# A change to a kernel

A Trainium2 kernel in Tile for eight cores. Each change is traced through the code before it is run; then its result is given, and at the end why.

## The inputs

From the reference program:

~~~python
D_MODEL = 1024
BATCH = 1
SEQ = 256
DEPTH = 2
PLE_DIM = 256
MIX_WIDTH = D_MODEL
RET_HEAD_DIM = 128
RET_HEADS = (MIX_WIDTH // 2) // RET_HEAD_DIM
RET_WIDTH = RET_HEADS * RET_HEAD_DIM
MOBA_HEAD_DIM = 128
MOBA_HEADS = (MIX_WIDTH - RET_WIDTH) // MOBA_HEAD_DIM
MOBA_WIDTH = MOBA_HEADS * MOBA_HEAD_DIM
SPLIT_SIZES = [RET_WIDTH] * 4 + [MOBA_WIDTH] * 4
IN_WIDTH = sum(SPLIT_SIZES)
RET_CHUNK = 128
MOBA_BLOCK = 256
MOBA_TOPK = 3
MOBA_Q_CHUNK = 64
N_BUCKETS = 32
MAX_DISTANCE = 2048
ROPE_THETA = 10000.0
EPS = 1e-6
NEG_INF = -1e30
kernel_name = "hymba_retention_moba_hybrid"
_drawn_inputs = setup_float32
def setup_float32(seed: int = 0) -> dict:
    key = jax.random.key(0)
    ks = jax.random.split(key, 12)
    f = jnp.float32
    nrm = jax.random.normal
    return {
        "x": nrm(ks[0], (BATCH, SEQ, D_MODEL), f),
        "p": nrm(ks[1], (DEPTH, BATCH, SEQ, PLE_DIM), f),
        "norm_g": 1.0 + 0.02 * nrm(ks[2], (DEPTH, D_MODEL), f),
        "w_in": nrm(ks[3], (DEPTH, D_MODEL, IN_WIDTH), f) * D_MODEL ** -0.5,
        "ret_norm_g": 1.0 + 0.02 * nrm(ks[4], (DEPTH, RET_WIDTH), f),
        "q_norm_g": 1.0 + 0.02 * nrm(ks[5], (DEPTH, MOBA_HEAD_DIM), f),
        "k_norm_g": 1.0 + 0.02 * nrm(ks[6], (DEPTH, MOBA_HEAD_DIM), f),
        "rel_bias": 0.5 * nrm(ks[7], (N_BUCKETS, MOBA_HEADS), f),
        "w_out": nrm(ks[8], (DEPTH, MIX_WIDTH, D_MODEL), f) * MIX_WIDTH ** -0.5,
        "w_ple": nrm(ks[9], (DEPTH, PLE_DIM, D_MODEL), f) * PLE_DIM ** -0.5,
        "ple_norm_g": 1.0 + 0.02 * nrm(ks[10], (DEPTH, D_MODEL), f),
        "w_ple_gate": nrm(ks[11], (DEPTH, D_MODEL, D_MODEL), f) * D_MODEL ** -0.5,
    }
def setup_float32(seed=0):
    import zlib
    import numpy as np
    out = dict(_drawn_inputs(seed))
    spreads = {}
    factors = {'ret_norm_g': 5.927,
     'q_norm_g': 8.0,
     'k_norm_g': 8.0,
     'ple_norm_g': 4.621,
     'rel_bias': 5.015}
    for name, (base, spread) in spreads.items():
        noise = np.random.default_rng([zlib.crc32(name.encode()), seed]).standard_normal(out[name].shape)
        drawn = base * np.exp(spread * noise) if base else spread * noise
        out[name] = __import__('jax').numpy.asarray(drawn.astype(out[name].dtype))
    for name, factor in factors.items():
        out[name] = (out[name] * factor).astype(out[name].dtype)
    return out
def setup_inputs():
    return {k: jnp.asarray(v).astype(jnp.bfloat16) for k, v in setup_float32(0).items()}
~~~

## The kernel

This version passes the check below. Parts that the changes do not touch are left out, as marked.

~~~python
import contextlib
import math
import ml_dtypes
import numpy as np
import concourse.bass as bass
from concourse import mybir
BF = mybir.dt.bfloat16
F32 = mybir.dt.float32
I32 = mybir.dt.int32
AF = mybir.ActivationFunctionType
OP = mybir.AluOpType
GROUPS = [list(range(8))]
EPS = 1e-6
S = 256
ALL = ("core_a", "core_b", "hbm")
DM = 1024
def input_shard_spec():
    return {
        "w_in": (None, None, "core_a"),
        "rel_bias": (None, ("core_b", "hbm")),
        "ret_norm_g": (None, ("core_b", "hbm")),
        "w_out": (None, None, ALL),
        "w_ple_gate": (None, None, ALL),
        "w_ple": (None, None, ALL),
        "ple_norm_g": (None, ALL),
    }
NCOL = 24
F_TAB = NCOL + 128 + 256
def core_tables():
    tab = np.zeros((8, 128, F_TAB), np.float32)
# ... lines 31 to 35 left out
    sin = np.sin(ang).astype(np.float32)
    tri = (np.arange(128)[:, None] <= np.arange(128)[None, :]).astype(np.float32)
    rd = math.sqrt(128.0)
    i = np.arange(128)
    for c in range(8):
        moba = c >= 4
        f = 1.0 if moba else 0.0
        log_g = math.log1p(-(2.0 ** (-5.0 - (c % 4))))
        for t in range(2):
            n = t * 128 + i
            if moba:
                tab[c, :, 2 * t] = EPS * rd
                tab[c, :, 2 * t + 1] = EPS * rd
            else:
                tab[c, :, 2 * t] = rd * np.exp(-2.0 * n * log_g)
                tab[c, :, 2 * t + 1] = rd * np.exp(2.0 * n * log_g)
        tab[c, :, 4] = f
        tab[c, :, 5] = 1.0 - f
        tab[c, :, 6] = f * rd / 128.0
        tab[c, :, 7] = 0.5 * f
        tab[c, :, 8] = (1.0 - f) / 128.0
        tab[c, :, 9] = (1.0 - f) * EPS
        tab[c, :, 10] = -(1.0 - f) / 128.0
        tab[c, :, 12] = 0.5 * (1.0 - f)
        for j in range(4):
            tab[c, :, 16 + j] = (i % 4 == j)
        tab[c, :, NCOL:NCOL + 128] = (1.0 - f) * tri
        for t in range(2):
            o = NCOL + 128 + t * 128
            if not moba:
                tab[c, :, o:o + 64] = cos[t * 128:(t + 1) * 128]
                tab[c, :, o + 64:o + 128] = sin[t * 128:(t + 1) * 128]
    return tab
def bucket_onehot():
    oh = np.zeros((33, 384), np.float32)
    for k in range(384):
        dist = 255 - k
        if dist < 0:
            oh[32, k] = 1.0
        elif dist < 16:
            oh[dist, k] = 1.0
        else:
            v = np.float32(np.log(np.float32(dist) / np.float32(16))) / np.float32(math.log(2048 / 16)) * np.float32(16)
            oh[min(31, 16 + int(v)), k] = 1.0
    return oh
LAT = {
    ("P", "A"): 0.2, ("P", "V"): 0.2, ("P", "G"): 0.2,
    ("V", "P"): 0.17, ("V", "A"): 0.12, ("V", "G"): 0.155, ("V", "V"): 0.06,
    ("A", "P"): 0.19, ("A", "V"): 0.035, ("A", "G"): 0.155,
    ("G", "P"): 0.15, ("G", "V"): 0.07, ("G", "A"): 0.08,
}
class Plan:
    def __init__(self, nbanks=8):
        self.ops, self.lastw, self.readers = [], {}, {}
        self.nbanks = nbanks
    def add(self, eng, cost, reads, writes, fn, q=0.0, net=False, bias=0.0):
        r, w = reads.split(), writes.split()
        preds = set()
        for n in r + w:
            if n in self.lastw:
                preds.add(self.lastw[n])
        for n in w:
            preds.update(self.readers.get(n, ()))
        i = len(self.ops)
        for n in w:
            self.lastw[n] = i
            self.readers[n] = []
        for n in r:
            if n not in w:
                self.readers.setdefault(n, []).append(i)
        self.ops.append(dict(eng=eng, cost=cost, preds=preds, fn=fn, q=q, net=net, bias=bias,
                             banks=[n for n in dict.fromkeys(r + w) if n[0] == "#"]))
    def run(self, banks):
        ops = self.ops
# ... lines 110 to 114 left out
        def tail(o):
            if not o["q"]:
                return o["cost"]
            return o["cost"] + o["q"] + (0.6 if o["net"] else 2.1)
# ... lines 119 to 137 left out
        def est(i):
            o = ops[i]
            t = te.get(o["eng"], 0.0)
            for p in o["preds"]:
                t = max(t, done[p] + (0.0 if ops[p]["q"] else LAT.get((ops[p]["eng"], o["eng"]), 0.0)))
            need = [b for b in o["banks"] if b not in held]
            if need:
                if len(need) > len(free):
                    return None
                t = max(t, sorted(free)[len(need) - 1][0] + 0.1)
            return t
        while ready:
# ... lines 150 to 168 left out
            else:
                done[i] = te[eng]
            for b in o["banks"]:
                if uses[b] == 0:
                    free.append((te[eng], held.pop(b)))
                    o.setdefault("rel", []).append(b)
            o["map"] = None
            order.append(i)
            for s_ in succ[i]:
# ... lines 178 to 180 left out
        self.start, self.done, self.order = start, done, order
        free = [(0.0, k) for k in range(self.nbanks)]
        left = {}
        for o in ops:
            for b in o["banks"]:
                left[b] = left.get(b, 0) + 1
        cur = {}
        for i in order:
            o = ops[i]
            for b in o["banks"]:
                if b not in cur:
                    free.sort()
                    cur[b] = free.pop(0)[1]
                left[b] -= 1
            o["fn"]({b: banks[cur[b]] for b in o["banks"]})
            for b in o["banks"]:
                if left[b] == 0:
                    free.append((start[i] + o["cost"], cur.pop(b)))
def kernel(tc, ins, outs):
    nc = tc.nc
    out = outs[0]
    x, p, w_in = ins["x"], ins["p"], ins["w_in"]
    v, a, g, pe, sp = nc.vector, nc.scalar, nc.gpsimd, nc.tensor, nc.sync
    tabs = core_tables()
    tabs_d = nc.inline_tensor(np.ascontiguousarray(tabs[:, :, 0:NCOL]).reshape(8 * 128, NCOL), name="core_tabs")
    mask_d = nc.inline_tensor(np.ascontiguousarray(tabs[:, :, NCOL:NCOL + 128]).astype(ml_dtypes.bfloat16).reshape(8 * 128, 128), name="core_mask")
    rope_d = nc.inline_tensor(np.ascontiguousarray(tabs[:, :, NCOL + 128:]).reshape(8 * 128, 256), name="core_rope")
    oh_d = nc.inline_tensor(bucket_onehot().astype(ml_dtypes.bfloat16), name="bucket_oh")
    id_d = nc.inline_tensor(np.eye(128).astype(ml_dtypes.bfloat16), name="ident_c")
    idf_d = nc.inline_tensor(np.eye(128).astype(np.float32), name="identf_c")
    with contextlib.ExitStack() as st:
        cp = st.enter_context(tc.sbuf_pool(name="const", bufs=1))
        dr = st.enter_context(tc.tile_pool(name="dram", bufs=1, space=bass.MemoryType.DRAM))
        ps = st.enter_context(tc.psum_pool(name="ps", bufs=1))
        banks = [ps.tile([128, 512], F32, name=f"bank{k}") for k in range(8)]
        def T(shape, dt, name):
            return cp.tile(shape, dt, name=name)
        x_sb = [T([128, DM], BF, f"x_sb{t}") for t in range(2)]
        wqk = [[T([128, 4, 2, 128], BF, f"wqk{l}{h}") for h in range(2)] for l in range(2)]
        wvz = [[T([128, 4, 2, 128], BF, f"wvz{l}{h}") for h in range(2)] for l in range(2)]
# ... lines 221 to 223 left out
        tab = T([128, NCOL], F32, "tab")
        mask = T([128, 128], BF, "mask")
        rope = T([128, 256], F32, "rope")
        ident = T([128, 128], BF, "ident")
# ... lines 228 to 230 left out
        vrow = T([16, 128], BF, "vrow")
# ... lines 232 to 238 left out
        mhalf = T([128, 4], F32, "mhalf")
        warm = T([128, 1], F32, "warm")
        f_c = tab[:, 4:5]
        nf_c = tab[:, 5:6]
        LT = [(l, t) for l in range(2) for t in range(2)]
        D = {}
# ... lines 245 to 259 left out
        cc = st.enter_context(tc.collective(replica_groups=GROUPS, shared_outs=outs_, sems=len(outs_)))
        sems = list(cc.sems)
        st.enter_context(tc.manual_schedule())
        L = Plan()
        add = L.add
        def bf(bank, n):
            return bank[:].bitcast(BF)[:, 0:n]
        def gather(name, l, t, rows=False):
            def fn(B):
                o, i = D[name + "A", l, t], D[name + "s", l, t]
                sem = sems.pop(0)
                n = cc.remote_dma_broadcast_einops(
                    o[:], i[:], remote_sem=sem, repeat="R p f -> S (R p) f" if rows else "R p f -> S p R f")
                cc.wait_inc(sem, n, acquire=[o[:]])
            add("G", 0.06, f"{name}s{l}{t}", f"{name}A{l}{t} sent_{name}{l}{t}", fn, q=0.02 if rows else 0.73, net=True)
        def dma(eng, q, reads, writes, o, i):
            e = {"S": sp, "A": a}[eng]
            add(eng, 0.45 if eng == "S" else 0.6, reads, writes, lambda B: e.dma_start(out=o, in_=i), q=q)
        reg = {}
        def get_pid(B):
            reg["pid"] = sp.partition_id()
            reg["hoff"] = (reg["pid"] % 4) * 128
        def ddma(q, writes, o, fi, reads=""):
            add("S", 0.46, "pid " + reads, writes, lambda B: sp.dma_start(out=o, in_=fi()), q=q)
        def load_win(l, dst, nm, j0, h, j):
            src = w_in[l].rearrange("(k q) (j c) -> q k j c", q=128, j=4)
            ddma(0.73, f"{nm}{l}{h}{j}", dst[l][h][:, :, j, :],
                 lambda: src[:, 4 * h:4 * h + 4, j0 + j, bass.ds(reg["hoff"], 128)])
        def load_sq(name, dst, nm, l, h):
            src = ins[name][l].rearrange("(k q) c -> q k c", q=128)
            dma("S", 0.73, "", f"{nm}{l}{h}", dst[l][:, 4 * h:4 * h + 4, :], src[:, 4 * h:4 * h + 4, :])
        def flat(ap):
            return ap.rearrange("l c -> (l c)").unsqueeze(0)
        add("V", 0.05, "", "rb1", lambda B: v.memset(rb[32:33, :], -1e30))
        add("V", 0.14, "", "ones", lambda B: v.memset(ones[:], 1.0))
        add("V", 0.14, "", "onesf", lambda B: v.memset(onesf[:], 1.0))
        add("V", 0.05, "", "warm", lambda B: v.memset(warm[:], 0.0))
        add("G", 0.05, "", "mhalf", lambda B: g.memset(mhalf[:], -0.5))
        dma("A", 0.18, "", "ident", ident[:], id_d[:, :])
        dma("A", 0.03, "", "vrow", vrow[:], ins["norm_g"][:, :].rearrange("l (k c) -> (l k) c", c=128))
        dma("A", 0.76, "", "x1", x_sb[1][:], x[0, 128:256, :])
        add("A", 1.4, "warm", "warm", lambda B: a.activation(warm[:], warm[:], AF.Exp), bias=60.0)
        dma("S", 0.76, "", "x0", x_sb[0][:], x[0, 0:128, :])
        add("S", 0.95, "", "pid", get_pid, bias=60.0)
        for h in range(2):
            for j in range(2):
                load_win(0, wqk, "wqk", 0, h, j)
        ddma(0.07, "tab", tab[:], lambda: tabs_d[bass.ds(reg["pid"] * 128, 128), :])
        ddma(0.364, "rope", rope[:], lambda: rope_d[bass.ds(reg["pid"] * 128, 128), :])
        dma("A", 0.02, "", "rb0", rb[0:32, :], ins["rel_bias"][:, :])
        dma("A", 0.07, "", "oh", oh[:], oh_d[:, :])
        dma("A", 0.01, "", "rows1a", rows1[0:1, 0:256], flat(ins["q_norm_g"][:, :]))
        dma("A", 0.01, "", "rows1b", rows1[0:1, 256:512], flat(ins["k_norm_g"][:, :]))
        dma("S", 0.01, "", "rows2a", rows2[0:1, 0:256], flat(ins["ret_norm_g"][:, :]))
        dma("S", 0.01, "", "rows2b", rows2[0:1, 256:512], flat(ins["ple_norm_g"][:, :]))
        for h in range(2):
            for j in range(2):
                load_win(0, wvz, "wvz", 2, h, j)
        ddma(0.18, "mask", mask[:], lambda: mask_d[bass.ds(reg["pid"] * 128, 128), :])
        ddma(0.01, "grow", grow[:], lambda: ins["norm_g"][1:2, bass.ds(reg["pid"] * 128, 128)])
        for h in range(2):
            load_sq("w_out", wo, "wo", 0, h)
# ... lines 322 to 330 left out
        add("V", 0.08, "#gT", "gT", lambda B: v.tensor_copy(gT[:], bf(B["#gT"], 16)))
# ... lines 332 to 334 left out
        def emit_xt(t):
            for hf in range(2):
                nm = f"#xt{t}{hf}"
                def tr(B, hf=hf, nm=nm):
                    for k in range(4):
                        c = (4 * hf + k) * 128
                        pe.transpose(bf(B[nm], 512)[:, k * 128:(k + 1) * 128], x_sb[t][:, c:c + 128], ident[:])
                def ev(B, hf=hf, nm=nm):
                    v.tensor_tensor(
                        xT[t][:, 4 * hf:4 * hf + 4, :], bf(B[nm], 512).rearrange("q (k c) -> q k c", k=4),
                        gT[:, 4 * hf:4 * hf + 4].unsqueeze(2).to_broadcast([128, 4, 128]), OP.mult)
# ... lines 346 to 350 left out
        tb = T([128, 256], F32, "tb")
        bsb = T([128, 384], F32, "bsb")
        rbB = T([33, 128], BF, "rbB")
        bdr = dr.tile([128 * 384], F32, name="bdr")
        add("V", 0.13, "rb0 rb1", "rbB", lambda B: v.tensor_copy(rbB[:], rb[:, 0:1].to_broadcast([33, 128])))
# ... lines 356 to 362 left out
        add("V", 0.66, "#grp tab", "gqk", lambda B: v.tensor_scalar(gqk[:], B["#grp"][:], f_c, None, OP.mult))
        def cs(t, i):
            o = t * 128 + i * 64
            return rope[:, o:o + 64]
        def emit_ce(l, t, eng):
            e = {"V": v, "G": g}[eng]
            for h in range(2):
                o = 256 * h + 128 * l
                add(eng, 0.2 if eng == "V" else 0.41, "gqk rope", f"ce{l}{t}{h}", lambda B, h=h, o=o: e.tensor_tensor(
                    Ce[l][t][:, h, :].rearrange("q (a c) -> q a c", a=2), gqk[:, o:o + 128].rearrange("q (a c) -> q a c", a=2),
                    cs(t, 0).unsqueeze(1).to_broadcast([128, 2, 64]), OP.add))
# ... lines 374 to 378 left out
        xe = [[T([128, 128], F32, f"xe{l}{t}") for t in range(2)] for l in range(2)]
        e05 = [[T([128, 128], F32, f"e05{l}{t}") for t in range(2)] for l in range(2)]
        gown = T([128, 1], F32, "gown")
        add("P", 0.43, "rows2a rows2b ones", "#grp2", lambda B: pe.matmul(B["#grp2"][:], ones[0:1, :], rows2[:], start=True, stop=True))
        add("V", 0.45, "#grp2 tab", "Gn", lambda B: v.tensor_scalar(
            Gn[:].rearrange("q l c -> q (l c)"), B["#grp2"][:, 0:256], tab[:, 12:13], tab[:, 7:8], OP.mult, OP.add))
        add("A", 0.27, "#grp2", "plb", lambda B: a.copy(plb[:].rearrange("q l c -> q (l c)"), B["#grp2"][:, 256:512]))
        add("P", 0.06, "grow ident", "#gown", lambda B: pe.transpose(bf(B["#gown"], 1), grow[:], ident[0:1, 0:1]))
        add("V", 0.07, "#gown", "gown", lambda B: v.tensor_copy(gown[:], bf(B["#gown"], 1)))
        def trxo(B):
            for t in range(2):
                pe.transpose(bf(B["#xo"], 256)[:, t * 128:(t + 1) * 128], xo[:, t, :], ident[:])
        add("P", 0.21, "xo ident", "#xo", trxo)
        for t in range(2):
            add("V", 0.2, "#xo", f"xres0{t}", lambda B, t=t: v.tensor_copy(xres[0][t][:], bf(B["#xo"], 256)[:, t * 128:(t + 1) * 128]))
# ... lines 394 to 396 left out
        for l in range(2):
            for t in range(2):
                nm, pp = f"#pt{l}{t}", f"#pp{l}{t}"
                def tr(B, l=l, t=t, nm=nm):
                    for k in range(2):
                        pe.transpose(bf(B[nm], 256)[:, k * 128:(k + 1) * 128], p_sb[:, l, t, k * 128:(k + 1) * 128], ident[:])
                def mm(B, l=l, t=t, pp=pp):
                    for k in range(2):
                        pe.matmul(B[pp][:, 0:128], pT[:, l, k, t * 128:(t + 1) * 128], wpl[:, l, k, :], start=(k == 0), stop=(k == 1))
                add("P", 0.21, f"p{l} ident", nm, tr)
                add("V", 0.2, nm, f"pT{l}{t}", lambda B, l=l, t=t, nm=nm: v.tensor_copy(
                    pT[:, l, :, t * 128:(t + 1) * 128], bf(B[nm], 256).rearrange("q (k c) -> q k c", k=2)))
                add("P", 0.21, f"pT{l}{t} wpl{l}", pp, mm)
                add("A", 0.25, pp, f"pss{l}{t}", lambda B, l=l, t=t, pp=pp: a.activation(
                    jp[:], B[pp][:, 0:128], AF.Square, accum_out=pss[:, 2 * l + t:2 * l + t + 1]))
                add("V", 0.2, f"{pp} plb", f"e05{l}{t}", lambda B, l=l, t=t, pp=pp: v.tensor_tensor(
                    e05[l][t][:], B[pp][:, 0:128], plb[:, l, :], OP.mult))
        add("P", 0.1, "pss00 pss01 pss10 pss11 identf", "#prp", lambda B: pe.transpose(B["#prp"][0:4, 0:128], pss[:], identf[:]))
        add("V", 0.2, "#prp", "prs00", lambda B: v.tensor_copy(D["prs", 0, 0][:], B["#prp"][0:4, 0:128]))
        gather("pr", 0, 0, rows=True)
        wr = T([128, 4], F32, "wr")
        rpl = T([128, 4], F32, "rpl")
        add("P", 0.06, "prA00 tab", "#rt", lambda B: pe.matmul(B["#rt"][:, 0:4], D["prA", 0, 0][:], tab[0:32, 16:20], start=True, stop=True))
        add("V", 0.07, "#rt", "wr", lambda B: v.tensor_scalar(wr[:], B["#rt"][:, 0:4], 4.0 / DM, 4.0 * EPS, OP.mult, OP.add))
        add("G", 0.99, "wr mhalf", "rpl", lambda B: g.tensor_tensor(rpl[:], wr[:], mhalf[:], OP.pow))
        for l, t in LT:
            c = 2 * l + t
            e = v if l == 0 else g
            add("V" if l == 0 else "G", 0.2 if l == 0 else 0.57, "rpl", f"e05{l}{t}", lambda B, l=l, t=t, c=c, e=e: e.tensor_scalar(
                e05[l][t][:], e05[l][t][:], rpl[:, c:c + 1], None, OP.mult))
        for t in range(2):
            add("V", 0.2, f"e050{t} xo", f"xe0{t}", lambda B, t=t: v.tensor_tensor(xe[0][t][:], e05[0][t][:], xo[:, t, :], OP.add))
        qkT = [T([128, 2, 256], BF, f"qkT{l}") for l in range(2)]
        vb = {(l, t): T([128, 128], BF, f"vb{l}{t}") for l, t in LT}
        def attention(l, t):
            s_ = f"{l}{t}"
            def TT(shape, dt, name):
                return T(shape, dt, name + s_)
            src = xT[t] if l == 0 else D["x2A", 0, t]
            def srcn(h):
                return f"xT{t}{h}" if l == 0 else f"x2A0{t}"
            qpn, vzn = "#qp" + s_, "#vz" + s_
            def proj(h, wt, nm):
                def fn(B):
                    for k in range(4 * h, 4 * h + 4):
                        pe.matmul(B[nm][:, 0:256], src[:, k, :], wt[l][h][:, k % 4].rearrange("q j c -> q (j c)"),
                                  start=(k == 0), stop=(k == 7))
                return fn
            for h in range(2):
                add("P", 0.85, f"{srcn(h)} wqk{l}{h}0 wqk{l}{h}1", qpn, proj(h, wqk, qpn))
            w, r, wB = TT([128, 2], F32, "w"), TT([128, 2], F32, "r"), TT([128, 2], F32, "wB")
            if l == 0:
                ssn = f"ssx{t}"
            else:
                ssn = "#sst" + s_
                add("P", 0.06, f"r2A0{t} onesf", ssn, lambda B: pe.matmul(
                    B[ssn][:, 0:1], D["r2A", 0, t][:], onesf[:, 0:1], start=True, stop=True))
            def wfn(B):
                ss = ssx[:, t:t + 1] if l == 0 else B[ssn][:, 0:1]
                v.tensor_scalar(w[:, 0:1], ss, 1.0 / DM, EPS, OP.mult, OP.add)
                v.tensor_scalar(w[:, 1:2], ss, 4.0 / DM, 4.0 * EPS, OP.mult, OP.add)
            add("V", 0.14, ssn, "w" + s_, wfn)
            add("V", 0.13, f"w{s_} tab", "wB" + s_, lambda B: v.tensor_scalar(wB[:], tab[:, 2 * t:2 * t + 2], w[:, 0:1], None, OP.mult))
            add("G", 0.66, f"w{s_} mhalf", "r" + s_, lambda B: g.tensor_tensor(r[:], w[:], mhalf[:, 0:2], OP.pow))
            ssqk, jk = TT([128, 2], F32, "ssqk"), TT([128, 128], BF, "jk")
            for h in range(2):
                add("A", 0.26, qpn, f"ssqk{s_}{h}", lambda B, h=h: a.activation(
                    jk[:], B[qpn][:, h * 128:(h + 1) * 128], AF.Square, accum_out=ssqk[:, h:h + 1]))
            arg, sqk = TT([128, 2], F32, "arg"), TT([128, 2], F32, "sqk")
            add("V", 0.13, f"ssqk{s_}0 ssqk{s_}1 wB{s_} tab", "arg" + s_, lambda B: v.scalar_tensor_tensor(
                arg[:], ssqk[:], tab[:, 6:7], wB[:], OP.mult, OP.add))
            add("G", 0.66, f"arg{s_} mhalf", "sqk" + s_, lambda B: g.tensor_tensor(sqk[:], arg[:], mhalf[:, 0:2], OP.pow))
            ra, rbt = TT([128, 256], F32, "ra"), TT([128, 2, 2, 64], F32, "rbt")
            sn = cs(t, 1).unsqueeze(1).to_broadcast([128, 2, 64])
            def qv(B):
                return B[qpn][:, 0:256].rearrange("p (a h c) -> p a h c", a=2, h=2)
            add("V", 0.335, f"{qpn} ce{s_}0 ce{s_}1", "ra" + s_, lambda B: v.tensor_tensor(
                ra[:], B[qpn][:, 0:256], Ce[l][t][:].rearrange("q h c -> q (h c)"), OP.mult))
            add("V", 0.2, f"{qpn} rope", f"rbt{s_}0", lambda B: v.scalar_tensor_tensor(
                rbt[:, :, 0, :], qv(B)[:, :, 1, :], -1.0, sn, OP.mult, OP.mult))
            add("V", 0.2, f"{qpn} rope", f"rbt{s_}1", lambda B: v.tensor_tensor(rbt[:, :, 1, :], qv(B)[:, :, 0, :], sn, OP.mult))
            qkr, junk = TT([128, 256], BF, "qkr"), TT([128, 2], F32, "junk")
            tpn = "#tqk" + s_
            for h in range(2):
                add("V", 0.27, f"ra{s_} rbt{s_}0 rbt{s_}1 sqk{s_}", f"qkr{s_}{h}", lambda B, h=h: v.tensor_tensor_reduce(
                    qkr[:, h * 128:(h + 1) * 128], ra[:, h * 128:(h + 1) * 128],
                    rbt[:, h].rearrange("p a c -> p (a c)"), sqk[:, h:h + 1], 0.0, OP.add, OP.add, junk[:, h:h + 1]))
                add("P", 0.1, f"qkr{s_}{h} ident", tpn, lambda B, h=h: pe.transpose(
                    bf(B[tpn], 256)[:, h * 128:(h + 1) * 128], qkr[:, h * 128:(h + 1) * 128], ident[:]))
            kq = qkT[l]
            add("A", 0.26, tpn, "kq" + s_, lambda B: a.copy(
                kq[:, :, t * 128:(t + 1) * 128], bf(B[tpn], 256).rearrange("q (h c) -> q h c", h=2)))
            n = 128 * (t + 1)
            kqs = " ".join(f"kq{l}{u}" for u in range(t + 1))
            sn_, rn = "#s" + s_, "#r" + s_
            add("P", 0.11 * (t + 1), kqs, sn_, lambda B: pe.matmul(
                B[sn_][:, 0:n], kq[:, 0, t * 128:(t + 1) * 128], kq[:, 1, 0:n], start=True, stop=True))
            ns, nmx = TT([128, 256], F32, "ns"), TT([128, 1], F32, "nmx")
            add("V", 0.07 + 0.135 * (t + 1), f"{sn_} tb", "ns" + s_, lambda B: v.tensor_tensor_reduce(
                ns[:, 0:n], B[sn_][:, 0:n], tb[:, 256 - n:256], -1.0, 3e38, OP.add, OP.min, nmx[:]))
            def rmm(B):
                for kb in range(t + 1):
                    pe.matmul(B[rn][:, kb * 128:(kb + 1) * 128], kq[:, 1, kb * 128:(kb + 1) * 128],
                              kq[:, 0, t * 128:(t + 1) * 128], start=True, stop=True)
            add("P", 0.11 * (t + 1), kqs, rn, rmm)
            RT, E, rs = TT([128, 256], BF, "RT"), TT([128, 256], BF, "E"), TT([128, 1], F32, "rs")
            add("A", 0.28 + 0.107 * (t + 1), "ns" + s_, f"E{s_} rs{s_}", lambda B: a.activation(
                E[:, 0:n], ns[:, 0:n], AF.Exp, scale=-1.0, bias=nmx[:], accum_out=rs[:]))
            add("V", 0.2, f"{rn} mask", "RTa" + s_, lambda B: v.tensor_tensor(RT[:, t * 128:n], B[rn][:, t * 128:n], mask[:], OP.mult))
            if t:
                add("V", 0.26, f"{rn} tab", "RTb" + s_, lambda B: v.tensor_scalar(RT[:, 0:128], B[rn][:, 0:128], nf_c, None, OP.mult))
            for h in range(2):
                add("P", 0.85, f"{srcn(h)} wvz{l}{h}0 wvz{l}{h}1", vzn, proj(h, wvz, vzn))
            vs, sv, nm, th = TT([128, 128], F32, "vs"), TT([128, 1], F32, "sv"), TT([128, 1], F32, "nm"), TT([128, 128], F32, "th")
            zr, zg = TT([128, 128], F32, "zr"), TT([128, 128], F32, "zg")
            add("A", 0.35, f"{vzn} r{s_}", "vs" + s_, lambda B: a.activation(vs[:], B[vzn][:, 0:128], AF.Copy, scale=r[:, 0:1], accum_out=sv[:]))
            add("V", 0.13, f"vs{s_} tab", "nm" + s_, lambda B: v.tensor_scalar(nm[:], sv[:], tab[:, 10:11], None, OP.mult))
            add("V", 0.2, f"vs{s_} nm{s_}", "vb" + s_, lambda B: v.tensor_scalar(vb[l, t][:], vs[:], nm[:], None, OP.add))
            add("A", 0.25, f"{vzn} r{s_}", "th" + s_, lambda B: a.activation(th[:], B[vzn][:, 128:256], AF.Tanh, scale=r[:, 1:2]))
            add("V", 0.263, f"{vzn} r{s_} Gn", "zr" + s_, lambda B: v.scalar_tensor_tensor(
                zr[:], B[vzn][:, 128:256], r[:, 0:1], Gn[:, l, :], OP.mult, OP.mult))
            add("V", 0.2, f"th{s_} zr{s_}", "zg" + s_, lambda B: v.scalar_tensor_tensor(zg[:], th[:], 1.0, zr[:], OP.add, OP.mult))
            ten, opn = "#te" + s_, "#op" + s_
            def tre(B):
                for kb in range(t + 1):
                    pe.transpose(bf(B[ten], 256)[:, kb * 128:(kb + 1) * 128], E[:, kb * 128:(kb + 1) * 128], ident[:])
            add("P", 0.11 * (t + 1), f"E{s_} ident", ten, tre)
            ET, t1b = TT([128, 256], BF, "ET"), TT([128, 1], F32, "t1b")
            add("A", 0.14 + 0.107 * (t + 1), f"{ten} tab", "ET" + s_, lambda B: a.activation(ET[:, 0:n], bf(B[ten], 256)[:, 0:n], AF.Copy, scale=f_c))
            def t1fn(B):
                v.scalar_tensor_tensor(t1b[:], rs[:], f_c, rs[:], OP.mult, OP.mult)
                v.tensor_scalar(t1b[:], t1b[:], tab[:, 9:10], None, OP.add)
            add("V", 0.39, f"rs{s_} tab", "t1b" + s_, t1fn)
            def omm1(B):
                for kb in range(t + 1):
                    pe.matmul(B[opn][:, 0:128], RT[:, kb * 128:(kb + 1) * 128], vb[l, kb][:], start=(kb == 0), stop=False)
            def omm2(B):
                for kb in range(t + 1):
                    pe.matmul(B[opn][:, 0:128], ET[:, kb * 128:(kb + 1) * 128], vb[l, kb][:], start=False, stop=(kb == t))
            vbs = " ".join(f"vb{l}{u}" for u in range(t + 1))
            add("P", 0.11 * (t + 1), f"RTa{s_} {'RTb' + s_ if t else ''} {vbs}", opn, omm1)
            add("P", 0.11 * (t + 1), f"ET{s_} {vbs}", opn, omm2)
            so_, jo, ao, sc, o = TT([128, 1], F32, "so"), TT([128, 128], BF, "jo"), TT([128, 1], F32, "ao"), TT([128, 1], F32, "sc"), TT([128, 128], BF, "o")
            add("A", 0.26, opn, "so" + s_, lambda B: a.activation(jo[:], B[opn][:, 0:128], AF.Square, accum_out=so_[:]))
            add("V", 0.13, f"so{s_} t1b{s_} tab", "ao" + s_, lambda B: v.scalar_tensor_tensor(ao[:], so_[:], tab[:, 8:9], t1b[:], OP.mult, OP.add))
            add("G", 0.505, f"ao{s_} mhalf", "sc" + s_, lambda B: g.tensor_tensor(sc[:], ao[:], mhalf[:, 0:1], OP.pow))
            add("V", 0.263, f"{opn} sc{s_} zg{s_}", "o" + s_, lambda B: v.scalar_tensor_tensor(o[:], B[opn][:, 0:128], sc[:], zg[:], OP.mult, OP.mult))
            ton = "#to" + s_
            add("P", 0.107, f"o{s_} ident", ton, lambda B: pe.transpose(bf(B[ton], 128), o[:], ident[:]))
            add("V", 0.13, ton, "os" + s_, lambda B: v.tensor_copy(D["os", l, t][:], bf(B[ton], 128)))
            gather("o", l, t)
        def tail(l, t):
            s_ = f"{l}{t}"
            def TT(shape, dt, name):
                return T(shape, dt, name + s_)
            oA, xA = D["oA", l, t], D["x1A", l, t]
            ypn, y2n, gpn, xpn, r1n = "#yp" + s_, "#y2" + s_, "#gp" + s_, "#xp" + s_, "#r1" + s_
            def chain(nm, lhs, rhs):
                def half(h):
                    def fn(B):
                        for k in range(4 * h, 4 * h + 4):
                            pe.matmul(B[nm][:, 0:128], lhs(k), rhs(k), start=(k == 0), stop=(k == 7))
                    return fn
                return half
# ... lines 561 to 565 left out
            add("V", 0.2, f"{ypn} xres{s_}", "x1s" + s_, lambda B: v.tensor_tensor(D["x1s", l, t][:], B[ypn][:, 0:128], xres[l][t][:], OP.add))
# ... lines 567 to 570 left out
            add("V", 0.2, r1n, "r1s" + s_, lambda B: v.tensor_copy(D["r1s", l, t][:], B[r1n][0:1, 0:128]))
# ... lines 572 to 575 left out
            add("V", 0.2, f"{y2n} xe{s_}", "bs" + s_, lambda B: v.tensor_tensor(bs[:], B[y2n][:, 0:128], xe[l][t][:], OP.add))
# ... lines 577 to 583 left out
            add("V", 0.07, rbn, "w1" + s_, lambda B: v.tensor_scalar(w1[:], B[rbn][:, 0:1], 4.0 / DM, 4.0 * EPS, OP.mult, OP.add))
            add("G", 0.505, f"w1{s_} mhalf", "r1" + s_, lambda B: g.tensor_tensor(r1[:], w1[:], mhalf[:, 0:1], OP.pow))
            add("A", 0.25, f"{gpn} r1{s_}", "tg" + s_, lambda B: a.activation(tg[:], B[gpn][:, 0:128], AF.Tanh, scale=r1[:]))
            x2s = D["x2s", l, t]
            if l == 0:
                u = TT([128, 128], BF, "u")
                add("V", 0.2, f"tg{s_} e05{s_}", "u" + s_, lambda B: v.tensor_tensor(u[:], tg[:], e05[l][t][:], OP.mult))
                add("P", 0.107, f"u{s_} ident", xpn, lambda B: pe.matmul(B[xpn][:, 0:128], u[:], ident[:], start=False, stop=True))
                add("V", 0.26, f"{xpn} gown", "x2s" + s_, lambda B: v.tensor_scalar(x2s[:], B[xpn][:, 0:128], gown[:], None, OP.mult))
                gather("x2", l, t)
                sq2 = TT([128, 128], BF, "sq2")
                r2n = "#r2" + s_
                add("A", 0.16, xpn, "sq2" + s_, lambda B: a.activation(sq2[:], B[xpn][:, 0:128], AF.Square))
                add("P", 0.107, f"sq2{s_} ones", r2n, lambda B: pe.matmul(B[r2n][0:1, 0:128], ones[:, 0:1], sq2[:], start=True, stop=True))
                add("V", 0.2, r2n, "r2s" + s_, lambda B: v.tensor_copy(D["r2s", l, t][:], B[r2n][0:1, 0:128]))
                gather("r2", l, t, rows=True)
                uf, x2t = TT([128, 128], F32, "uf"), TT([128, 128], F32, "x2t")
                add("G", 0.41, f"tg{s_} e05{s_}", "uf" + s_, lambda B: g.tensor_tensor(uf[:], tg[:], e05[l][t][:], OP.mult))
                add("G", 0.41, f"uf{s_} bs{s_}", "x2t" + s_, lambda B: g.tensor_tensor(x2t[:], uf[:], bs[:], OP.add))
                add("G", 0.41, f"x2t{s_} e051{t}", f"xe1{t}", lambda B: g.tensor_tensor(xe[1][t][:], x2t[:], e05[1][t][:], OP.add))
                xrn = "#xr" + s_
                add("P", 0.22, f"x2t{s_} identf", xrn, lambda B: pe.transpose(B[xrn][:, 0:128], x2t[:], identf[:]))
                add("V", 0.2, xrn, f"xres1{t}", lambda B: v.tensor_copy(xres[1][t][:], B[xrn][:, 0:128]))
            else:
                u = TT([128, 128], F32, "u")
                add("V", 0.2, f"tg{s_} e05{s_}", "u" + s_, lambda B: v.tensor_tensor(u[:], tg[:], e05[l][t][:], OP.mult))
                add("V", 0.2, f"u{s_} bs{s_}", "x2s" + s_, lambda B: v.tensor_tensor(x2s[:], u[:], bs[:], OP.add))
                gather("x2", l, t)
                dma("S", 0.76, "x2A" + s_, "out" + s_, out[0, t * 128:(t + 1) * 128, :], D["x2A", l, t][:].rearrange("q r f -> q (r f)"))
        attention(0, 0)
        attention(0, 1)
        tail(0, 0)
        tail(0, 1)
        for (h, j), aft in zip([(0, 0), (0, 1), (1, 0), (1, 1)], ["o00", "o01", "x100", "x101"]):
            add("G", 0.06, f"sent_{aft}", f"wqk1{h}{j}", lambda B, h=h, j=j: g.memset(wqk[1][h][0:1, 0, j, 0:1], 0.0), bias=30.0)
            load_win(1, wqk, "wqk", 0, h, j)
        for h in range(2):
            for j in range(2):
                add("G", 0.06, "sent_x201", f"wvz1{h}{j}", lambda B, h=h, j=j: g.memset(wvz[1][h][0:1, 0, j, 0:1], 0.0))
                load_win(1, wvz, "wvz", 2, h, j)
        for nm, name, dst in (("wo", "w_out", wo), ("wg", "w_ple_gate", wg)):
            for h in range(2):
                add("G", 0.06, "sent_x201", f"{nm}1{h}", lambda B, h=h, dst=dst: g.memset(dst[1][0:1, 4 * h, 0:1], 0.0))
                load_sq(name, dst, nm, 1, h)
        emit_ce(1, 0, "V")
        emit_ce(1, 1, "V")
        attention(1, 0)
        attention(1, 1)
        tail(1, 0)
        tail(1, 1)
        L.run(banks)
~~~

## The check

Each version is built for the chip and then run in the instruction-level simulator with its race detector on. The run must end, and the outputs must be finite and agree with the reference within bounds. A version can fail by a data race, a semaphore race, a deadlock, NaN or inf, wrong values, a read of memory that it has not written, or a refusal by the build. The simulator fills memory that was never written with NaN and refuses most reads of bytes that still belong to an earlier tile. Tile gives a tile its slot at its first write; tiles of one tag take their slots in the order in which the code first writes them, while other ready work may be reordered; a deadlock over slots is found when the kernel is built.

## Change 1, to the kernel above

~~~diff
--- before.py
+++ after.py
@@ -51,11 +51,12 @@
                 tab[c, :, 2 * t + 1] = rd * np.exp(2.0 * n * log_g)
         tab[c, :, 4] = f
         tab[c, :, 5] = 1.0 - f
-        tab[c, :, 6] = f * rd / 128.0
+        tab[c, :, 6] = math.sqrt(f * rd / 128.0)
         tab[c, :, 7] = 0.5 * f
-        tab[c, :, 8] = (1.0 - f) / 128.0
+        tab[c, :, 8] = math.sqrt((1.0 - f) / 128.0)
         tab[c, :, 9] = (1.0 - f) * EPS
         tab[c, :, 10] = -(1.0 - f) / 128.0
+        tab[c, :, 13] = 3e38 if moba else -1e30
         tab[c, :, 12] = 0.5 * (1.0 - f)
         for j in range(4):
             tab[c, :, 16 + j] = (i % 4 == j)
@@ -84,12 +85,15 @@
     ("A", "P"): 0.19, ("A", "V"): 0.035, ("A", "G"): 0.155,
     ("G", "P"): 0.15, ("G", "V"): 0.07, ("G", "A"): 0.08,
 }
+PE_SCALE = 0.55
 class Plan:
-    def __init__(self, nbanks=8):
+    def __init__(self, nbanks=7):
         self.ops, self.lastw, self.readers = [], {}, {}
         self.nbanks = nbanks
     def add(self, eng, cost, reads, writes, fn, q=0.0, net=False, bias=0.0):
         r, w = reads.split(), writes.split()
+        if eng == "P":
+            cost = 0.03 + cost * PE_SCALE
         preds = set()
         for n in r + w:
             if n in self.lastw:
@@ -185,6 +189,7 @@
             for b in o["banks"]:
                 left[b] = left.get(b, 0) + 1
         cur = {}
+        tpe = self.fill_from
         for i in order:
             o = ops[i]
             for b in o["banks"]:
@@ -192,6 +197,10 @@
                     free.sort()
                     cur[b] = free.pop(0)[1]
                 left[b] -= 1
+            if o["eng"] == "P":
+                for _ in range(int((start[i] - tpe - 0.1) / 0.22)):
+                    self.fill()
+                tpe = max(tpe, start[i] + o["cost"])
             o["fn"]({b: banks[cur[b]] for b in o["banks"]})
             for b in o["banks"]:
                 if left[b] == 0:
@@ -272,9 +281,9 @@
                     o[:], i[:], remote_sem=sem, repeat="R p f -> S (R p) f" if rows else "R p f -> S p R f")
                 cc.wait_inc(sem, n, acquire=[o[:]])
             add("G", 0.06, f"{name}s{l}{t}", f"{name}A{l}{t} sent_{name}{l}{t}", fn, q=0.02 if rows else 0.73, net=True)
-        def dma(eng, q, reads, writes, o, i):
+        def dma(eng, q, reads, writes, o, i, bias=0.0):
             e = {"S": sp, "A": a}[eng]
-            add(eng, 0.45 if eng == "S" else 0.6, reads, writes, lambda B: e.dma_start(out=o, in_=i), q=q)
+            add(eng, 0.45 if eng == "S" else 0.6, reads, writes, lambda B: e.dma_start(out=o, in_=i), q=q, bias=bias)
         reg = {}
         def get_pid(B):
             reg["pid"] = sp.partition_id()
@@ -290,17 +299,19 @@
             dma("S", 0.73, "", f"{nm}{l}{h}", dst[l][:, 4 * h:4 * h + 4, :], src[:, 4 * h:4 * h + 4, :])
         def flat(ap):
             return ap.rearrange("l c -> (l c)").unsqueeze(0)
+        fillw = T([128, 512], BF, "fillw")
+        v.memset(fillw[:], 0.0)
         add("V", 0.05, "", "rb1", lambda B: v.memset(rb[32:33, :], -1e30))
         add("V", 0.14, "", "ones", lambda B: v.memset(ones[:], 1.0))
         add("V", 0.14, "", "onesf", lambda B: v.memset(onesf[:], 1.0))
         add("V", 0.05, "", "warm", lambda B: v.memset(warm[:], 0.0))
         add("G", 0.05, "", "mhalf", lambda B: g.memset(mhalf[:], -0.5))
-        dma("A", 0.18, "", "ident", ident[:], id_d[:, :])
-        dma("A", 0.03, "", "vrow", vrow[:], ins["norm_g"][:, :].rearrange("l (k c) -> (l k) c", c=128))
-        dma("A", 0.76, "", "x1", x_sb[1][:], x[0, 128:256, :])
-        add("A", 1.4, "warm", "warm", lambda B: a.activation(warm[:], warm[:], AF.Exp), bias=60.0)
-        dma("S", 0.76, "", "x0", x_sb[0][:], x[0, 0:128, :])
-        add("S", 0.95, "", "pid", get_pid, bias=60.0)
+        dma("A", 0.18, "", "ident", ident[:], id_d[:, :], bias=300.0)
+        dma("A", 0.03, "", "vrow", vrow[:], ins["norm_g"][:, :].rearrange("l (k c) -> (l k) c", c=128), bias=180.0)
+        dma("A", 0.76, "", "x1", x_sb[1][:], x[0, 128:256, :], bias=200.0)
+        add("A", 1.4, "warm", "warm", lambda B: a.activation(warm[:], warm[:], AF.Exp), bias=150.0)
+        dma("S", 0.76, "", "x0", x_sb[0][:], x[0, 0:128, :], bias=300.0)
+        add("S", 0.95, "", "pid", get_pid, bias=200.0)
         for h in range(2):
             for j in range(2):
                 load_win(0, wqk, "wqk", 0, h, j)
@@ -421,9 +432,12 @@
         add("G", 0.99, "wr mhalf", "rpl", lambda B: g.tensor_tensor(rpl[:], wr[:], mhalf[:], OP.pow))
         for l, t in LT:
             c = 2 * l + t
-            e = v if l == 0 else g
-            add("V" if l == 0 else "G", 0.2 if l == 0 else 0.57, "rpl", f"e05{l}{t}", lambda B, l=l, t=t, c=c, e=e: e.tensor_scalar(
-                e05[l][t][:], e05[l][t][:], rpl[:, c:c + 1], None, OP.mult))
+            if l == 0:
+                add("V", 0.2, "rpl", f"e05{l}{t}", lambda B, l=l, t=t, c=c: v.tensor_scalar(
+                    e05[l][t][:], e05[l][t][:], rpl[:, c:c + 1], None, OP.mult))
+            else:
+                add("A", 0.25, "rpl", f"e05{l}{t}", lambda B, l=l, t=t, c=c: a.activation(
+                    e05[l][t][:], e05[l][t][:], AF.Copy, scale=rpl[:, c:c + 1]))
         for t in range(2):
             add("V", 0.2, f"e050{t} xo", f"xe0{t}", lambda B, t=t: v.tensor_tensor(xe[0][t][:], e05[0][t][:], xo[:, t, :], OP.add))
         qkT = [T([128, 2, 256], BF, f"qkT{l}") for l in range(2)]
@@ -458,14 +472,12 @@
             add("V", 0.14, ssn, "w" + s_, wfn)
             add("V", 0.13, f"w{s_} tab", "wB" + s_, lambda B: v.tensor_scalar(wB[:], tab[:, 2 * t:2 * t + 2], w[:, 0:1], None, OP.mult))
             add("G", 0.66, f"w{s_} mhalf", "r" + s_, lambda B: g.tensor_tensor(r[:], w[:], mhalf[:, 0:2], OP.pow))
-            ssqk, jk = TT([128, 2], F32, "ssqk"), TT([128, 128], BF, "jk")
-            for h in range(2):
-                add("A", 0.26, qpn, f"ssqk{s_}{h}", lambda B, h=h: a.activation(
-                    jk[:], B[qpn][:, h * 128:(h + 1) * 128], AF.Square, accum_out=ssqk[:, h:h + 1]))
-            arg, sqk = TT([128, 2], F32, "arg"), TT([128, 2], F32, "sqk")
-            add("V", 0.13, f"ssqk{s_}0 ssqk{s_}1 wB{s_} tab", "arg" + s_, lambda B: v.scalar_tensor_tensor(
-                arg[:], ssqk[:], tab[:, 6:7], wB[:], OP.mult, OP.add))
-            add("G", 0.66, f"arg{s_} mhalf", "sqk" + s_, lambda B: g.tensor_tensor(sqk[:], arg[:], mhalf[:, 0:2], OP.pow))
+            ssqk, jk, sqk = TT([128, 2], F32, "ssqk"), TT([128, 128], BF, "jk"), TT([128, 2], F32, "sqk")
+            for h in range(2):
+                add("A", 0.26, f"{qpn} tab", f"ssqk{s_}{h}", lambda B, h=h: a.activation(
+                    jk[:], B[qpn][:, h * 128:(h + 1) * 128], AF.Square, scale=tab[:, 6:7], accum_out=ssqk[:, h:h + 1]))
+                add("G", 0.5, f"ssqk{s_}{h} wB{s_}", f"sqk{s_}{h}", lambda B, h=h: g.tensor_scalar(
+                    sqk[:, h:h + 1], ssqk[:, h:h + 1], wB[:, h:h + 1], -0.5, OP.add, OP.pow))
             ra, rbt = TT([128, 256], F32, "ra"), TT([128, 2, 2, 64], F32, "rbt")
             sn = cs(t, 1).unsqueeze(1).to_broadcast([128, 2, 64])
             def qv(B):
@@ -478,7 +490,7 @@
             qkr, junk = TT([128, 256], BF, "qkr"), TT([128, 2], F32, "junk")
             tpn = "#tqk" + s_
             for h in range(2):
-                add("V", 0.27, f"ra{s_} rbt{s_}0 rbt{s_}1 sqk{s_}", f"qkr{s_}{h}", lambda B, h=h: v.tensor_tensor_reduce(
+                add("V", 0.27, f"ra{s_} rbt{s_}0 rbt{s_}1 sqk{s_}{h}", f"qkr{s_}{h}", lambda B, h=h: v.tensor_tensor_reduce(
                     qkr[:, h * 128:(h + 1) * 128], ra[:, h * 128:(h + 1) * 128],
                     rbt[:, h].rearrange("p a c -> p (a c)"), sqk[:, h:h + 1], 0.0, OP.add, OP.add, junk[:, h:h + 1]))
                 add("P", 0.1, f"qkr{s_}{h} ident", tpn, lambda B, h=h: pe.transpose(
@@ -492,8 +504,8 @@
             add("P", 0.11 * (t + 1), kqs, sn_, lambda B: pe.matmul(
                 B[sn_][:, 0:n], kq[:, 0, t * 128:(t + 1) * 128], kq[:, 1, 0:n], start=True, stop=True))
             ns, nmx = TT([128, 256], F32, "ns"), TT([128, 1], F32, "nmx")
-            add("V", 0.07 + 0.135 * (t + 1), f"{sn_} tb", "ns" + s_, lambda B: v.tensor_tensor_reduce(
-                ns[:, 0:n], B[sn_][:, 0:n], tb[:, 256 - n:256], -1.0, 3e38, OP.add, OP.min, nmx[:]))
+            add("V", 0.07 + 0.135 * (t + 1), f"{sn_} tb tab", "ns" + s_, lambda B: v.tensor_tensor_reduce(
+                ns[:, 0:n], B[sn_][:, 0:n], tb[:, 256 - n:256], -1.0, tab[:, 13:14], OP.add, OP.min, nmx[:]))
             def rmm(B):
                 for kb in range(t + 1):
                     pe.matmul(B[rn][:, kb * 128:(kb + 1) * 128], kq[:, 1, kb * 128:(kb + 1) * 128],
@@ -522,11 +534,10 @@
                     pe.transpose(bf(B[ten], 256)[:, kb * 128:(kb + 1) * 128], E[:, kb * 128:(kb + 1) * 128], ident[:])
             add("P", 0.11 * (t + 1), f"E{s_} ident", ten, tre)
             ET, t1b = TT([128, 256], BF, "ET"), TT([128, 1], F32, "t1b")
-            add("A", 0.14 + 0.107 * (t + 1), f"{ten} tab", "ET" + s_, lambda B: a.activation(ET[:, 0:n], bf(B[ten], 256)[:, 0:n], AF.Copy, scale=f_c))
+            add("A", 0.14 + 0.107 * (t + 1), f"{ten} tab", "ET" + s_, lambda B: a.activation(ET[:, 0:n], bf(B[ten], 256)[:, 0:n], AF.Copy))
             def t1fn(B):
-                v.scalar_tensor_tensor(t1b[:], rs[:], f_c, rs[:], OP.mult, OP.mult)
-                v.tensor_scalar(t1b[:], t1b[:], tab[:, 9:10], None, OP.add)
-            add("V", 0.39, f"rs{s_} tab", "t1b" + s_, t1fn)
+                v.tensor_scalar(t1b[:], rs[:], rs[:], tab[:, 9:10], OP.mult, OP.add)
+            add("V", 0.13, f"rs{s_} tab", "t1b" + s_, t1fn)
             def omm1(B):
                 for kb in range(t + 1):
                     pe.matmul(B[opn][:, 0:128], RT[:, kb * 128:(kb + 1) * 128], vb[l, kb][:], start=(kb == 0), stop=False)
@@ -536,10 +547,9 @@
             vbs = " ".join(f"vb{l}{u}" for u in range(t + 1))
             add("P", 0.11 * (t + 1), f"RTa{s_} {'RTb' + s_ if t else ''} {vbs}", opn, omm1)
             add("P", 0.11 * (t + 1), f"ET{s_} {vbs}", opn, omm2)
-            so_, jo, ao, sc, o = TT([128, 1], F32, "so"), TT([128, 128], BF, "jo"), TT([128, 1], F32, "ao"), TT([128, 1], F32, "sc"), TT([128, 128], BF, "o")
-            add("A", 0.26, opn, "so" + s_, lambda B: a.activation(jo[:], B[opn][:, 0:128], AF.Square, accum_out=so_[:]))
-            add("V", 0.13, f"so{s_} t1b{s_} tab", "ao" + s_, lambda B: v.scalar_tensor_tensor(ao[:], so_[:], tab[:, 8:9], t1b[:], OP.mult, OP.add))
-            add("G", 0.505, f"ao{s_} mhalf", "sc" + s_, lambda B: g.tensor_tensor(sc[:], ao[:], mhalf[:, 0:1], OP.pow))
+            so_, jo, sc, o = TT([128, 1], F32, "so"), TT([128, 128], BF, "jo"), TT([128, 1], F32, "sc"), TT([128, 128], BF, "o")
+            add("A", 0.26, f"{opn} tab", "so" + s_, lambda B: a.activation(jo[:], B[opn][:, 0:128], AF.Square, scale=tab[:, 8:9], accum_out=so_[:]))
+            add("G", 0.5, f"so{s_} t1b{s_}", "sc" + s_, lambda B: g.tensor_scalar(sc[:], so_[:], t1b[:], -0.5, OP.add, OP.pow))
             add("V", 0.263, f"{opn} sc{s_} zg{s_}", "o" + s_, lambda B: v.scalar_tensor_tensor(o[:], B[opn][:, 0:128], sc[:], zg[:], OP.mult, OP.mult))
             ton = "#to" + s_
             add("P", 0.107, f"o{s_} ident", ton, lambda B: pe.transpose(bf(B[ton], 128), o[:], ident[:]))
@@ -598,9 +608,9 @@
                 add("V", 0.2, r2n, "r2s" + s_, lambda B: v.tensor_copy(D["r2s", l, t][:], B[r2n][0:1, 0:128]))
                 gather("r2", l, t, rows=True)
                 uf, x2t = TT([128, 128], F32, "uf"), TT([128, 128], F32, "x2t")
-                add("G", 0.41, f"tg{s_} e05{s_}", "uf" + s_, lambda B: g.tensor_tensor(uf[:], tg[:], e05[l][t][:], OP.mult))
-                add("G", 0.41, f"uf{s_} bs{s_}", "x2t" + s_, lambda B: g.tensor_tensor(x2t[:], uf[:], bs[:], OP.add))
-                add("G", 0.41, f"x2t{s_} e051{t}", f"xe1{t}", lambda B: g.tensor_tensor(xe[1][t][:], x2t[:], e05[1][t][:], OP.add))
+                add("V", 0.2, f"tg{s_} e05{s_}", "uf" + s_, lambda B: v.tensor_tensor(uf[:], tg[:], e05[l][t][:], OP.mult))
+                add("V", 0.2, f"uf{s_} bs{s_}", "x2t" + s_, lambda B: v.tensor_tensor(x2t[:], uf[:], bs[:], OP.add))
+                add("V", 0.2, f"x2t{s_} e051{t}", f"xe1{t}", lambda B: v.tensor_tensor(xe[1][t][:], x2t[:], e05[1][t][:], OP.add))
                 xrn = "#xr" + s_
                 add("P", 0.22, f"x2t{s_} identf", xrn, lambda B: pe.transpose(B[xrn][:, 0:128], x2t[:], identf[:]))
                 add("V", 0.2, xrn, f"xres1{t}", lambda B: v.tensor_copy(xres[1][t][:], B[xrn][:, 0:128]))
@@ -614,21 +624,24 @@
         attention(0, 1)
         tail(0, 0)
         tail(0, 1)
-        for (h, j), aft in zip([(0, 0), (0, 1), (1, 0), (1, 1)], ["o00", "o01", "x100", "x101"]):
-            add("G", 0.06, f"sent_{aft}", f"wqk1{h}{j}", lambda B, h=h, j=j: g.memset(wqk[1][h][0:1, 0, j, 0:1], 0.0), bias=30.0)
-            load_win(1, wqk, "wqk", 0, h, j)
-        for h in range(2):
-            for j in range(2):
-                add("G", 0.06, "sent_x201", f"wvz1{h}{j}", lambda B, h=h, j=j: g.memset(wvz[1][h][0:1, 0, j, 0:1], 0.0))
-                load_win(1, wvz, "wvz", 2, h, j)
+        o_sent, r_sent, x_sent = "sent_o00 sent_o01", "sent_r100 sent_r101", "sent_x200 sent_x201"
+        HJ = [(h, j) for h in range(2) for j in range(2)]
+        def gated(after, dst, nm, load):
+            add("G", 0.06, after, nm, lambda B: g.memset(dst, 0.0))
+            load()
+        for n_, (h, j) in enumerate(HJ):
+            gated(o_sent if n_ == 0 else r_sent, wqk[1][h][0:1, 0, j, 0:1], f"wqk1{h}{j}", lambda: load_win(1, wqk, "wqk", 0, h, j))
+        for n_, (h, j) in enumerate(HJ):
+            gated(r_sent if n_ < 2 else x_sent, wvz[1][h][0:1, 0, j, 0:1], f"wvz1{h}{j}", lambda: load_win(1, wvz, "wvz", 2, h, j))
         for nm, name, dst in (("wo", "w_out", wo), ("wg", "w_ple_gate", wg)):
             for h in range(2):
-                add("G", 0.06, "sent_x201", f"{nm}1{h}", lambda B, h=h, dst=dst: g.memset(dst[1][0:1, 4 * h, 0:1], 0.0))
-                load_sq(name, dst, nm, 1, h)
+                gated(x_sent, dst[1][0:1, 4 * h, 0:1], f"{nm}1{h}", lambda: load_sq(name, dst, nm, 1, h))
         emit_ce(1, 0, "V")
         emit_ce(1, 1, "V")
         attention(1, 0)
         attention(1, 1)
         tail(1, 0)
         tail(1, 1)
+        L.fill = lambda: pe.matmul(banks[7][:], fillw[:, 0:128], fillw[:], start=True, stop=True)
+        L.fill_from = 1.0
         L.run(banks)
~~~

### Trace

1. The hunks in order:
   - `core_tables`: columns 6 and 8 become square roots; new column 13 (3e38 or -1e30).
   - `Plan`: `nbanks=7`, with PE costs scaled in `add`.
   - `run`: `fill()` calls go before PE operations, counted from `fill_from`.
   - `dma` takes `bias`; the startup entries get new biases.
   - `fillw` [128,512] BF, 1 KiB per partition, with a direct `v.memset`.
   - `e05[1][t]` scaling moves from G to A.
   - `ssqk` gets `scale=tab[:,6:7]`; `arg` goes; `sqk` is made per half on G.
   - The `ns` reduction starts from `tab[:,13:14]`.
   - `ET` loses `scale=f_c`; `t1fn` becomes one operation.
   - `so_` gets a scale, `ao` goes, and `sc` becomes a G `tensor_scalar`.
   - `uf`, `x2t` and `xe1` move to V.
   - The gates for layer 1 weights are rewritten.
   - `L.fill` writes `banks[7]`.

2. Table. NCOL is 24, so column 13 lies inside `tab` and before the selector columns 16 to 19. The copy `tabs[:, :, 0:NCOL]` carries it, and 3e38 is finite in fp32. Column 13 is printed as written only here, and the DMA named `tab` writes it. The loop runs over c with the scalar f, so `math.sqrt` receives a nonnegative number (0 or positive). Closed.

3. Seven banks. Does any planned operation still land on bank 7? The second pass builds `free` from `range(self.nbanks)`, so k is 0 to 6. It takes and returns banks in the same order as the first pass, so its held count follows that pass. The start of `run` is left out, as are parts of the tail, so whether the greedy plan can always find a bank among seven is not shown. The printed `est` returns None only when fewer banks are free than needed. Long holders in a tail are `#gp` and `#xp`, four banks for two tails, while others evacuate soon. No cycle is visible.

4. Fillers. `tpe` begins at 1.0. For an operation planned at 3.4 the count is int((3.4-1.0-0.1)/0.22)=10; at 3.5 after an end of 3.45 the quotient is negative, int gives 0 and the loop is empty; a 10 µs gap gives 45. Each is a matmul of [128,128] by [128,512] into 512 fp32, exactly one 2 KiB bank. Could a filler break an open group such as `omm1`/`omm2`, whose second part has `start=False`? The Trainium skill's PSUM page says a first matmul clears bits only over its own bank and quadrants. The groups sit in banks 0 to 6, so their bits survive. Nobody reads bank 7, and the page also says MATMULs complete in program order, so successive writes there are ordered. Closed.

5. Who writes `fillw`? `v.memset(fillw[:], 0.0)` is issued directly, before `L.run` emits any operation, and covers all 512 columns. It is a tile, so the PE read carries a tracked dependency on V. Both `L.fill` and `L.fill_from` are set before `L.run(banks)` reads them.

6. Biases. Does `reg["hoff"]` exist before `fi()` runs? Every `ddma` reads `pid`, written by `get_pid`; predecessors hold it ahead regardless of bias. The priorities reorder only independent entries.

7. `ssqk` and `sqk`. Old: arg = sum(q²)·t6 + wB. New: sum((q·sqrt(t6))²) + wB, then power -0.5; equal. On retention cores the sum is 0 and wB is rd·exp(...)·w, positive, so no zero enters the power. The G operands `ssqk`, `wB` and `sqk` are SBUF fp32, so G touches no PSUM; each is [128,1] in matching partitions. Names: A writes `ssqk{s}{h}`, G writes `sqk{s}{h}`, and V reads `sqk{s_}{h}`. No printed reader of plain `sqk` or `arg` remains.

8. `ns` on a retention core, t=0. `tb` holds -1e30 where masked, so ns is about +1e30 there and -(s+b) elsewhere. The minimum with an initial -1e30 gives nmx=-1e30. The exponent is then s+b-1e30 or -2e30, both finite, so E=0 and rs=0. Old ET was E·0, which the new unscaled ET equals. On a moba core 3e38 is the old constant. Is a pointer legal as the start value? The `qkr` call already passes an AP as the other scalar with an immediate beside it; here the roles swap. The Trainium skill says of VectorE that a scalar may be an immediate or a [P,1] operand, though this method's own argument check is not printed. One PSUM tensor input only. It closes for values; a small build risk stays.

9. `t1fn`. Old: rs²·f + t9. New: rs·rs + t9. Retention gives 0+EPS, and moba gives rs²+0 with rs at least about 1. Both pointer scalars are fp32, so they share a dtype. Fusing also removes a V read-after-write. Correct.

10. `so_` and `sc`. Retention: sum(o²)/128+EPS to the power -0.5, as before. Moba: scale 0 gives 0, plus rs², yielding 1/rs. o must be finite for 0·o: it is a bounded sum. A reads `#op` from PSUM, G reads only SBUF. `t1b` is written on V and named in the reads. Closed.

11. Moved operations. `a.activation(..., AF.Copy, scale=rpl[:, c:c+1])` in place matches the form of `vs`. V writes `uf`, `x2t` and `xe1` under the same names and reads SBUF fp32 tiles at partition 0; `xr` still reads `x2t`.

12. Gates. Do the closures capture the last loop values? `load()` is called inside `gated` at once, and `dst`, `nm` and `after` are parameters bound per call; the slice is evaluated at the call. Trips: n_=0 uses `sent_o00 sent_o01` for wqk1 h0 j0, n_=1 to 3 use `r_sent`; wvz uses `r_sent` for n_ 0 and 1, `x_sent` after. Memset and load share the name, so the load follows, and tiles are tracked. The gather of `r1` is in left-out lines; an absent name would merely drop a planning edge. Each gather pops its own semaphore in one deterministic order on all cores, so no shared wait arises.

13. Weighing. Values agree algebraically on both kinds of core, bank 7 is isolated, and every new name has a writer. The riskiest new access is the start value `tab[:,13:14]` with the unscaled `ET`; nmx=-1e30 making E zero closes it. Residual doubt is seven banks in hidden planning lines and operand acceptance at build. The expected result is a pass.

Verdict before the run: it passes the check (chance of passing: 82 in 100).

### Result

The version was refused by the build.

~~~text
AssertionError: tensor_scalar on nc.gpsimd: op0=add and op1=pow must each be one of bypass, add, subtract, mult, max, min, is_equal, is_gt, is_ge, is_le, is_lt, the Pool engine's TENSOR_SCALAR op set (neuron-cc: NCC_IXCG966 "Instruction engine check failed (Pool)"; a bit-vector op pair is a Vector-engine-only form there, NCC_IBIR766). not_equal and the bit-vector ops run on nc.vector.tensor_scalar; divide, pow, mod and abs_max on neither engine's tensor_scalar
~~~

## Trying a fix

The message refuses `tensor_scalar` on `nc.gpsimd` whose `op0=add` and `op1=pow`: `pow` is outside the Pool set and belongs to neither engine's `tensor_scalar`. The change introduced that pair when it fused `arg` with the power into `g.tensor_scalar(sqk..., -0.5, OP.add, OP.pow)`. The same slip stands in `sc`, where `ao` went. Trace steps 7 and 10 checked values and memory spaces, not this set. Moving either call to V would not help. A repair must supply the sum and then the power in an accepted form. `g.tensor_tensor` did both before: `pow` with `mhalf`, and `add` in the old `x2t`. Two such calls on G keep the change's engines, scales and removed V steps. `mhalf` must return to both read lists, so that the plan emits its memset first.

~~~diff
--- before.py
+++ after.py
@@ -477,6 +477,8 @@
                 add("A", 0.26, f"{qpn} tab", f"ssqk{s_}{h}", lambda B, h=h: a.activation(
                     jk[:], B[qpn][:, h * 128:(h + 1) * 128], AF.Square, scale=tab[:, 6:7], accum_out=ssqk[:, h:h + 1]))
-                add("G", 0.5, f"ssqk{s_}{h} wB{s_}", f"sqk{s_}{h}", lambda B, h=h: g.tensor_scalar(
-                    sqk[:, h:h + 1], ssqk[:, h:h + 1], wB[:, h:h + 1], -0.5, OP.add, OP.pow))
+                def sqkfn(B, h=h):
+                    g.tensor_tensor(sqk[:, h:h + 1], ssqk[:, h:h + 1], wB[:, h:h + 1], OP.add)
+                    g.tensor_tensor(sqk[:, h:h + 1], sqk[:, h:h + 1], mhalf[:, 0:1], OP.pow)
+                add("G", 0.65, f"ssqk{s_}{h} wB{s_} mhalf", f"sqk{s_}{h}", sqkfn)
             ra, rbt = TT([128, 256], F32, "ra"), TT([128, 2, 2, 64], F32, "rbt")
             sn = cs(t, 1).unsqueeze(1).to_broadcast([128, 2, 64])
@@ -550,5 +552,8 @@
             so_, jo, sc, o = TT([128, 1], F32, "so"), TT([128, 128], BF, "jo"), TT([128, 1], F32, "sc"), TT([128, 128], BF, "o")
             add("A", 0.26, f"{opn} tab", "so" + s_, lambda B: a.activation(jo[:], B[opn][:, 0:128], AF.Square, scale=tab[:, 8:9], accum_out=so_[:]))
-            add("G", 0.5, f"so{s_} t1b{s_}", "sc" + s_, lambda B: g.tensor_scalar(sc[:], so_[:], t1b[:], -0.5, OP.add, OP.pow))
+            def scfn(B):
+                g.tensor_tensor(sc[:], so_[:], t1b[:], OP.add)
+                g.tensor_tensor(sc[:], sc[:], mhalf[:, 0:1], OP.pow)
+            add("G", 0.65, f"so{s_} t1b{s_} mhalf", "sc" + s_, scfn)
             add("V", 0.263, f"{opn} sc{s_} zg{s_}", "o" + s_, lambda B: v.scalar_tensor_tensor(o[:], B[opn][:, 0:128], sc[:], zg[:], OP.mult, OP.mult))
             ton = "#to" + s_
~~~

Both refused calls are gone, and each replacement uses operations that the passing kernel already ran on G over fp32 SBUF. The sum and power touch the same partitions of one tracked tile, so the second call follows the first, and no tile is added. The changed cost of 0.65 may reorder the plan. The build stopped early, so the pointer start value `tab[:, 13:14]` or the seven-bank plan may still hide a fault; a pass remains more likely than not. Chance of passing: 72 in 100.

The patched version passed the check.

The passing run confirms that with both `pow` calls reshaped the change meets the check; it was not run on a chip. Neither hunk was run alone. The patch cures the fault for the check and gives up only the fusing of sum and power: G now takes two instructions at each place. "`mhalf` must return to both read lists" is too strong: `sc` already comes after the memset through `r`, `vs`, `vb` and `#op`; only layer 0's `sqk` has no such path.

## Why change 1 failed

The rule comes from the message: every op of a Pool `tensor_scalar` has to be in the listed set, whatever the operands' memory, dtype and shape. `pow` is accepted in `g.tensor_tensor`, as the starting kernel shows by passing. That kernel was protected because each printed power there takes its exponent from the tile `mhalf`, while V made the sum in a separate instruction.

On a chip. The build refuses this version, so no program exists and nothing reaches a chip.

The trace in hindsight. Step 7 went wrong. It checked the new `sqk` call for values, names, memory, dtype and partitions ("The G operands `ssqk`, `wB` and `sqk` are SBUF fp32, so G touches no PSUM"), and took for granted that Pool's `tensor_scalar` accepts `pow`. Step 10 repeated this for `sc` and ended "Closed". Neither asked whether the instruction form accepts `OP.pow`.

The printed code gave a hint, not proof: in every printed place the starting kernel's powers are `g.tensor_tensor` with `mhalf`, a tile kept full of -0.5, and no printed `tensor_scalar` there uses `pow`. The exact list had to be known as a builder rule.

Step 8 put its build risk on `tab[:, 13:14]` as a start value, and step 13 called that the riskiest new access and kept, beside the seven banks, a general doubt about "operand acceptance at build", without naming the two `pow` calls. The patched version leaves the call with `tab[:, 13:14]` alone and passes. Step 3's doubt about seven banks fell away likewise.

To carry over. When a change brings in a `tensor_scalar` on nc.gpsimd, check each of its ops against that instruction form's allowed set, not only the operands' memory, dtype and shape: `pow` is refused there, and by the message on nc.vector's `tensor_scalar` too.
